# A change to a kernel

A Trainium2 kernel in Tile for eight cores. Each change is traced through the code before it is run; then its result is given, and at the end why.

## The inputs

From the reference program:

~~~python
D_MODEL = 1024
BATCH = 1
SEQ = 1024
DEPTH = 1
HEAD_DIM = 128
HEADS_PER_GROUP = 4
ATTN_PATTERNS = ((128, 1), (512, 4), (2048, 16))
N_ATTN_HEADS = HEADS_PER_GROUP * len(ATTN_PATTERNS)
ATTN_QKV_WIDTH = N_ATTN_HEADS * HEAD_DIM
ATTN_OUT_WIDTH = HEADS_PER_GROUP * HEAD_DIM
FOURIER_GROUPS = 4
FOURIER_GROUP_DIM = 128
FOURIER_WIDTH = FOURIER_GROUPS * FOURIER_GROUP_DIM
N_BRANCHES = 2
IN_WIDTH = 3 * ATTN_QKV_WIDTH + FOURIER_WIDTH + N_BRANCHES * D_MODEL
D_FF = 2752
NUM_BUCKETS = 32
MAX_EXACT = 8
MAX_DISTANCE = 1024
NEG_INF = -1e30
LN_EPS = 1e-5
ALPHA = (2 * DEPTH) ** 0.25
BETA = (8 * DEPTH) ** -0.25
kernel_name = "hybrid_dilated_attn_fnet_macaron_encoder"
_drawn_inputs = setup_float32
def setup_float32(seed: int = 0) -> dict:
    key = jax.random.key(0)
    ks = jax.random.split(key, 20)
    def nrm(k, shape, scale):
        return jax.random.normal(k, shape, jnp.float32) * scale
    D, F = D_MODEL, D_FF
    return {
        "x": nrm(ks[0], (BATCH, SEQ, D), 1.0),
        "ln1_g": 1.0 + nrm(ks[1], (DEPTH, D), 0.02),
        "ln1_b": nrm(ks[2], (DEPTH, D), 0.02),
        "ffn1_w_gate": nrm(ks[3], (DEPTH, D, F), D ** -0.5),
        "ffn1_w_up": nrm(ks[4], (DEPTH, D, F), D ** -0.5),
        "ffn1_w_down": nrm(ks[5], (DEPTH, F, D), F ** -0.5 * BETA),
        "w_in": nrm(ks[6], (DEPTH, D, IN_WIDTH), D ** -0.5),
        "b_in": nrm(ks[7], (DEPTH, IN_WIDTH), 0.02),
        "rel_bias": nrm(ks[8], (NUM_BUCKETS, N_ATTN_HEADS), 0.5),
        "w_proj_attn": nrm(ks[9], (DEPTH, ATTN_OUT_WIDTH, D), ATTN_OUT_WIDTH ** -0.5),
        "w_proj_fourier": nrm(ks[10], (DEPTH, FOURIER_WIDTH, D), FOURIER_WIDTH ** -0.5),
        "w_out": nrm(ks[11], (DEPTH, D, D), D ** -0.5 * BETA),
        "ln2_g": 1.0 + nrm(ks[12], (DEPTH, D), 0.02),
        "ln2_b": nrm(ks[13], (DEPTH, D), 0.02),
        "ffn2_w_gate": nrm(ks[14], (DEPTH, D, F), D ** -0.5),
        "ffn2_w_up": nrm(ks[15], (DEPTH, D, F), D ** -0.5),
        "ffn2_w_down": nrm(ks[16], (DEPTH, F, D), F ** -0.5 * BETA),
        "ln3_g": 1.0 + nrm(ks[17], (DEPTH, D), 0.02),
        "ln3_b": nrm(ks[18], (DEPTH, D), 0.02),
    }
def setup_float32(seed=0):
    import zlib
    import numpy as np
    out = dict(_drawn_inputs(seed))
    spreads = {}
    factors = {'ln1_b': 2.692,
     'b_in': 8.0,
     'rel_bias': 4.519,
     'ln2_g': 2.862,
     'ln2_b': 2.719,
     'ln3_g': 2.875,
     'ln3_b': 2.903}
    for name, (base, spread) in spreads.items():
        noise = np.random.default_rng([zlib.crc32(name.encode()), seed]).standard_normal(out[name].shape)
        drawn = base * np.exp(spread * noise) if base else spread * noise
        out[name] = __import__('jax').numpy.asarray(drawn.astype(out[name].dtype))
    for name, factor in factors.items():
        out[name] = (out[name] * factor).astype(out[name].dtype)
    return out
def setup_inputs():
    return {k: jnp.asarray(v).astype(jnp.bfloat16) for k, v in setup_float32(0).items()}
~~~

## The kernel

This version passes the check below.

~~~python
from contextlib import ExitStack
import math
import numpy as np
import ml_dtypes
import concourse.bass as bass
from concourse import mybir
from concourse.masks import make_identity
from concourse.replica_groups import get_cc_xor_peer_info
BF = mybir.dt.bfloat16
F32 = mybir.dt.float32
AF = mybir.ActivationFunctionType
ALU = mybir.AluOpType
AX = mybir.AxisListType
ALPHA = 2 ** 0.25
EPS = 1e-5
NEG = -1e30
SCALE = 128 ** -0.5
KB = 1024
NF = 1376
HALF = 0.5 / ALPHA
G8 = [list(range(8))]
def input_shard_spec():
    return {
        "ffn1_w_gate": (None, None, "hbm"),
        "ffn1_w_up": (None, None, "hbm"),
        "ffn1_w_down": (None, "hbm", None),
        "ffn2_w_gate": (None, None, "hbm"),
        "ffn2_w_up": (None, None, "hbm"),
        "ffn2_w_down": (None, "hbm", None),
    }
def _bucket(rel):
    rel = np.asarray(rel)
    n = np.abs(rel)
    nf = np.maximum(n, 1).astype(np.float32)
    large = 8 + (np.log(nf / np.float32(8)) / np.float32(math.log(128.0)) * np.float32(8)).astype(np.int32)
    large = np.minimum(large, 15)
    return (rel > 0).astype(np.int32) * 16 + np.where(n < 8, n, large)
def _bias_onehot():
    d = np.arange(-256, 256)
    out = np.zeros((2, 33, 10, 512), np.float32)
    for p in range(2):
        for v, u in enumerate((1, 2, 4, 5, 0, 1, 3, 4, 6, 7)):
            if u < 6:
                m = (u % 3) - 1
                off = 4 * d + 2 * m + (0 if u < 3 else 1 - 2 * p)
                ok = np.abs(off) <= 64
                rel = off
            elif u == 6:
                ok = np.abs(d) <= 64
                rel = 4 * d
            else:
                ok = d % 4 == 0
                rel = 16 * (d // 4)
            b = _bucket(rel)
            for i in range(512):
                out[p, b[i] if ok[i] else 32, v, i] = 1.0
    return out.reshape(2, 33, 10 * 512).astype(ml_dtypes.bfloat16)
def _dft_seq():
    out = np.zeros((2, 128, 4, 2, 512), np.float64)
    row = np.arange(128)
    S, h, a, s = np.meshgrid(np.arange(8), np.arange(2), np.arange(16), np.arange(2), indexing="ij")
    base = (512 * h + 64 * S + 4 * a + 2 * s).reshape(-1)
    for p in range(2):
        f = base + p
        for c in range(4):
            n = 4 * row + 2 * (c % 2) + (p if c < 2 else 1 - p)
            ang = 2 * np.pi * ((n[:, None] * f[None, :]) % 1024) / 1024
            out[p, :, c, 0] = np.cos(ang) / 32
            out[p, :, c, 1] = -np.sin(ang) / 32
    return out.reshape(2, 128, 4096).astype(np.float32).astype(ml_dtypes.bfloat16)
def _dft_dim():
    i = np.arange(128)
    ang = 2 * np.pi * ((i[:, None] * i[None, :]) % 128) / 128
    m = np.concatenate([np.cos(ang), np.sin(ang)], 1) / math.sqrt(128)
    return m.astype(np.float32).astype(ml_dtypes.bfloat16)
def kernel(tc, ins, outs):
    nc = tc.nc
    t_oneh = nc.inline_tensor(_bias_onehot(), name="t_oneh")
    t_seq = nc.inline_tensor(_dft_seq(), name="t_seq")
    t_dim = nc.inline_tensor(_dft_dim(), name="t_dim")
    t_flip = nc.inline_tensor(np.eye(128, dtype=np.float32)[::-1].astype(ml_dtypes.bfloat16), name="t_flip")
    t_sgn = nc.inline_tensor(np.repeat(np.array([[1.0], [-1.0]], np.float32), 128, 1).reshape(2, 128, 1), name="t_sgn")
    with (
        tc.sbuf_pool(name="pers", bufs=1) as pers,
        tc.sbuf_pool(name="main", bufs=1) as main,
        tc.psum_pool(name="ps", bufs=8) as pp,
        tc.tile_pool(name="dr", bufs=1, space=bass.MemoryType.DRAM) as dp,
        tc.manual_schedule(),
    ):
        _body(tc, nc, ins, outs, pers, main, pp, dp, t_oneh, t_seq, t_dim, t_flip, t_sgn)
def _body(tc, nc, ins, outs, pers, main, pp, dp, t_oneh, t_seq, t_dim, t_flip, t_sgn):
    x = ins["x"][0]
    w_in = ins["w_in"][0]
    b_in = ins["b_in"][0]
    out = outs[0][0]
    def M(name, shape, dt, off):
        return main.tile(shape, dt, name=name, offset=int(off * KB))
    def PS(dt=F32, cols=512):
        return pp.tile([128, cols], dt, name="mm", tag="mm")
    wz = pers.tile([128, 512], BF, name="wz")
    nc.vector.memset(wz[:], 0.0)
    vpar = nc.vector.partition_id() % 2
    def warm(n, cols=512):
        ps = PS()
        for i in range(n):
            nc.tensor.matmul(ps[:, 0:cols], lhsT=wz[:, 0:128], rhs=wz[:, 0:cols], start=True, stop=True)
    recent = []
    SYNC = mybir.DependencyInfo(mybir.DependencyClass.Sync, mybir.DependencyReason.DATA)
    holds = []
    def hold(trigger):
        holds.append(trigger)
    def load(out_ap, in_ap, depth=3):
        d = nc.sync.dma_start(out=out_ap, in_=in_ap)
        while holds:
            tc.add_manual_dep(d.ins, holds.pop().ins.name, SYNC, reason="exchange first")
        if len(recent) >= depth:
            tc.add_manual_dep(d.ins, recent[-depth].ins.name, SYNC, reason="bounded queue")
        recent.append(d)
    xT = M("xT", [128, 2, 8, 128], BF, 65)
    xr = M("xr", [128, 2, 1024], BF, 134)
    w1g = M("w1g", [128, 8, NF], BF, 0)
    w1u = M("w1u", [128, 8, NF], BF, 21.5)
    w1d = M("w1d", [128, 11, 1024], BF, 43)
    a1 = M("a1", [128, 11, 2, 128], BF, 128)
    g1v = ins["ffn1_w_gate"][0].rearrange("(k p) f -> p k f", p=128)
    u1v = ins["ffn1_w_up"][0].rearrange("(k p) f -> p k f", p=128)
    d1 = ins["ffn1_w_down"][0]
    GR1 = [(0, 1), (2, 3), (4, 5), (6, 7), (8, 9, 10)]
    def width(c):
        return min(128, NF - 128 * c)
    nc.scalar.dma_start(out=w1g[:, 0:4, 0:256], in_=g1v[:, 0:4, 0:256])
    nc.scalar.dma_start(out=w1u[:, 0:4, 0:256], in_=u1v[:, 0:4, 0:256])
    pid = nc.sync.partition_id()
    slot = pid // 2
    par = pid % 2
    xv = x.rearrange("(h S e t) d -> h e S t d", h=2, S=4, e=2)
    for h in range(2):
        for o in range(2):
            q = 64 * (h ^ o)
            nc.sync.dma_start(out=xr[q:q + 64, h], in_=xv[h, bass.ds(1 - par if o else par, 1), bass.ds(slot, 1)].rearrange("e S t d -> (e S t) d"))
    for w, v in ((w1g, g1v), (w1u, u1v)):
        load(w[:, 4:8, 0:256], v[:, 4:8, 0:256], 6)
    def load_up1(g):
        c0, c1 = 128 * GR1[g][0], min(NF, 128 * GR1[g][-1] + 128)
        load(w1g[:, :, c0:c1], g1v[:, :, c0:c1], 6)
        load(w1u[:, :, c0:c1], u1v[:, :, c0:c1], 6)
    def load_down1(g):
        for c in GR1[g]:
            n = width(c)
            load(w1d[0:n, c, :], d1[128 * c:128 * c + n], 6)
    for g in range(1, 4):
        load_up1(g)
        load_down1(g - 1)
    ident = pers.tile([128, 128], BF, name="ident")
    make_identity(nc, ident[:])
    perm = pers.tile([128, 128], BF, name="perm")
    nc.gpsimd.tensor_copy(out=perm[:].rearrange("t (o c a) -> t o c a", o=2, c=4), in_=ident[:].rearrange("t (o a c) -> t o c a", o=2, c=4))
    mhalf = pers.tile([128, 1], F32, name="mhalf")
    nc.gpsimd.memset(mhalf[:], -0.5)
    relb = pers.tile([33, 32], BF, name="relb")
    nc.gpsimd.memset(relb[0:32, :], 0.0)
    nc.gpsimd.memset(relb[32:33, :], NEG)
    gpid = nc.gpsimd.partition_id()
    gslot = gpid // 2
    rows = pers.tile([44, 128], BF, name="rows")
    b_dyn = b_in[0:5120].rearrange("(m s c) -> s m c", s=4, c=128)
    nc.gpsimd.dma_start(out=rows[0:10, :], in_=b_dyn[bass.ds(gslot, 1)].rearrange("s m c -> (s m) c"))
    nc.gpsimd.dma_start(out=rows[10:12, :], in_=b_in[5120:7168].rearrange("(r m c) -> r m c", r=8, c=128)[bass.ds(gpid, 1)].rearrange("r m c -> (r m) c"))
    for i, nm in enumerate(["ln1_g", "ln1_b", "ln2_g", "ln2_b"]):
        nc.gpsimd.dma_start(out=rows[12 + 8 * i:20 + 8 * i, :], in_=ins[nm][0].rearrange("(m c) -> m c", c=128))
    for g in range(3):
        nc.gpsimd.dma_start(out=relb[0:32, g:g + 1], in_=ins["rel_bias"][:, bass.ds(gslot + 4 * g, 1)])
    sgn = pers.tile([128, 1], F32, name="sgn")
    nc.gpsimd.dma_start(out=sgn[:], in_=t_sgn[bass.ds(gpid % 2, 1)].rearrange("a p c -> (a p) c"))
    oneh = M("oneh", [33, 5120], BF, 144)
    wq = M("wq", [128, 8, 10, 128], BF, 104)
    wq_src = w_in[:, 0:5120].rearrange("(k p) (m s c) -> s k p m c", p=128, s=4, c=128)
    def load_wq(ks):
        for k in ks:
            for m in (0, 5):
                load(wq[:, k, m:m + 5], wq_src[bass.ds(slot, 1), k, :, m:m + 5].rearrange("s p m c -> (s p) m c"))
    load_up1(4)
    load_down1(3)
    load_down1(4)
    load_wq((0,))
    wg = M("wg", [128, 8, 256], BF, 124)
    bvb = pers.tile([128, 3, 128], BF, name="bvb")
    def xpose(h):
        for u in range(2):
            tp = PS(BF, 1024)
            for i in range(4):
                k = 4 * u + i
                nc.tensor.transpose(tp[:, i * 128:(i + 1) * 128], xr[:, h, k * 128:(k + 1) * 128], ident[:])
            s = tp[:, 0:512].rearrange("d (x a c) -> d x c a", a=16, c=4)
            o = xT[:, h, 4 * u:4 * u + 4].rearrange("d k (o c a) -> d (k o) c a", c=4, a=16)
            if u == 0:
                nc.scalar.copy(out=o, in_=s)
            else:
                nc.vector.tensor_copy(out=o, in_=s)
    def act1(cs, hs, pss):
        w = 128 * len(hs)
        groups = [[c for c in cs if width(c) == 128], [c for c in cs if width(c) < 128]]
        for part in groups:
            if part:
                n = width(part[0])
                m = w * len(part)
                p0 = w * (part[0] - cs[0])
                sg = pers.tile([128, 512], BF, name="sg", tag="sg", bufs=3)
                nc.scalar.activation(out=sg[0:n, 0:m], in_=pss[0][0:n, p0:p0 + m], func=AF.Silu)
                nc.vector.scalar_tensor_tensor(
                    out=a1[0:n, part[0]:part[-1] + 1, hs[0]:hs[-1] + 1].rearrange("f c h t -> f c (h t)"),
                    in0=pss[1][0:n, p0:p0 + m].rearrange("f (c x) -> f c x", x=w), scalar=HALF,
                    in1=sg[0:n, 0:m].rearrange("f (c x) -> f c x", x=w), op0=ALU.mult, op1=ALU.mult)
    def up1(cs, hs):
        pss = [PS(), PS()]
        w = 128 * len(hs)
        for ps, wt in zip(pss, (w1g, w1u)):
            for i, c in enumerate(cs):
                n = width(c)
                for k in range(8):
                    nc.tensor.matmul(ps[0:n, w * i:w * i + w].rearrange("f (h t) -> f h t", t=128), lhsT=wt[:, k, 128 * c:128 * c + n],
                                     rhs=xT[:, hs[0]:hs[-1] + 1, k, :], start=k == 0, stop=k == 7)
        act1(cs, hs, pss)
    def up1_first():
        pss = [[PS() for _ in range(2)] for _ in range(2)]
        for u in range(2):
            for j, wt in enumerate((w1g, w1u)):
                for c in range(2):
                    for k in range(4 * u, 4 * u + 4):
                        nc.tensor.matmul(pss[c][j][:, 0:128], lhsT=wt[:, k, 128 * c:128 * c + 128], rhs=xT[:, 0, k, :], start=k == 0, stop=k == 7)
        for c in range(2):
            act1((c,), (0,), pss[c])
    yA = {}
    def down1(h, cs):
        if h not in yA:
            yA[h] = [PS(), PS()]
        for c in cs:
            n = width(c)
            for dh in range(2):
                last = nc.tensor.matmul(yA[h][dh][:], lhsT=a1[0:n, c, h, :], rhs=w1d[0:n, c, dh * 512:(dh + 1) * 512], start=c == 0, stop=c == 10)
            if c == 0:
                hp = slice(64 * h, 64 * h + 64)
                for dh in range(2):
                    nc.tensor.matmul(yA[h][dh][hp, :], lhsT=perm[hp, hp], rhs=xr[hp, h, 512 * dh:512 * dh + 512], start=False, stop=False)
        return last
    ysend1 = M("ysend1", [128, 1024], BF, 138)
    ypart1 = M("ypart1", [128, 1024], BF, 140)
    hall = [[M(f"hall{h}{u}", [128, 8, 256], BF, 72 + 8 * h + 4 * u) for u in range(2)] for h in range(2)]
    h1T = [pers.tile([128, 2, 2, 4, 2, 16], BF, name=f"h1T{h}") for h in range(2)]
    h1R = pers.tile([128, 8, 2, 16, 2, 2], BF, name="h1R")
    st1 = pers.tile([128, 4, 6], F32, name="st1", tag="st")
    z1 = pers.tile([128, 1024], BF, name="z1", tag="z", bufs=2)
    vec = pers.tile([128, 44], F32, name="vec")
    qb = pers.tile([128, 3], F32, name="qb")
    gb = pers.tile([128, 2], F32, name="gb")
    ub = pers.tile([128, 1], F32, name="ub")
    bias = M("bias", [128, 4, 1024], BF, 136)
    def params():
        vec_ps = PS(BF, 1024)
        nc.tensor.transpose(vec_ps[:, 0:44], rows[:], ident[0:44, 0:44])
        nc.vector.tensor_copy(out=vec[:], in_=vec_ps[:, 0:44])
        nc.vector.tensor_scalar(out=qb[:], in0=vec[:, 0:3], scalar1=SCALE, scalar2=None, op0=ALU.mult)
        nc.vector.tensor_scalar(out=gb[:], in0=vec[:, 10:12], scalar1=0.5, scalar2=None, op0=ALU.mult)
    def bias_vectors():
        bvec = M("bvec", [128, 3, 512], BF, 69)
        dsc = dp.tile([3, 12, 512], BF, name="dsc")
        for b in range(3):
            bp = PS()
            n = min(4, 10 - 4 * b)
            for j in range(n):
                v = 4 * b + j
                nc.tensor.matmul(bp[32 * j:32 * j + 32, :], lhsT=relb[:], rhs=oneh[:, v * 512:(v + 1) * 512], start=True, stop=True)
            nc.scalar.copy(out=bvec[0:32 * n, b, :], in_=bp[0:32 * n, :])
        for j in range(4):
            n = 3 if j < 2 else 2
            nc.sync.dma_start(out=dsc[:].rearrange("g (b j) c -> j g b c", j=4)[j, :, 0:n], in_=bvec[32 * j:32 * j + 3, 0:n, :])
        dbase = dsc[:]
        def toep(dst, head, v, dims, shift):
            ap = [[1, 128]] + dims
            s = bass.AP(tensor=dbase.tensor, offset=dbase.offset + head * 6144 + v * 512 + 129 + shift, ap=ap)
            nc.sync.dma_start(out=dst, in_=s)
        def tables():
            b2 = bias[:].rearrange("p (s h) c -> p h s c", h=2)
            for h in range(2):
                toep_half(b2, h)
        def toep_half(b2, h):
            gc, ec = (256, 448) if h == 0 else (320, 256)
            toep(b2[:, h, :, 0:256], 2, 9, [[0, 2], [1, 256]], -128 * h)
            toep(b2[:, h, :, gc:gc + 192], 1, 8, [[0, 2], [1, 192]], -64 * h)
            sh = 128 if h == 0 else -16
            for s in range(2):
                toep(b2[:, h, s, ec:ec + 64].rearrange("p (a b) -> p a b", a=4), 0, 4 * s, [[512, 4], [1, 16]], sh)
                toep(b2[:, h, s, 512:1024].rearrange("p (a b) -> p a b", a=4), 0, 4 * s, [[512, 4], [1, 128]], 0)
        return tables
    def to_pair(cc, dst, src, sem):
        for arm in tc.SwitchCoreId([mybir.EngineType.Pool], n=128):
            peer = get_cc_xor_peer_info(arm.logical, 1)
            cc.remote_dma(dst, src, remote_sem=sem, pid=peer.peer_pid, routing_id=peer.peer_routing_id, dma_engine_mask=peer.peer_dma_mask)
        cc.wait_inc(sem, 16, acquire=[dst])
    def rstd_of(mv, eps, hp):
        rs = pers.tile([128, 1], F32, name="rs", tag="rs", bufs=2)
        ve = pers.tile([128, 1], F32, name="ve", tag="ve", bufs=2)
        nc.gpsimd.tensor_scalar(out=ve[hp], in0=mv[hp, 1:2], scalar1=eps, scalar2=None, op0=ALU.add)
        nc.gpsimd.tensor_tensor(out=rs[hp], in0=ve[hp], in1=mhalf[hp], op=ALU.pow)
        return rs
    def neg_mean(mv, rs, hp):
        nm = pers.tile([128, 1], F32, name="nm", tag="nm", bufs=2)
        nc.vector.tensor_scalar(out=nm[hp], in0=mv[hp, 0:1], scalar1=rs[hp], scalar2=-1.0, op0=ALU.mult, op1=ALU.mult)
        return nm
    def aggr(st, n, hp):
        mv = pers.tile([128, 2], F32, name="mv", tag="mv", bufs=2)
        nc.vector.bn_aggr(out=mv[hp], in_=st[hp, 0:n, :].rearrange("p a b -> p (a b)"))
        return mv
    def send1(h, cc, sem):
        op = slice(64 - 64 * h, 128 - 64 * h)
        nc.scalar.copy(out=ysend1[op, 0:512], in_=yA[h][0][op, :])
        d = nc.vector.tensor_copy(out=ysend1[op, 512:1024], in_=yA[h][1][op, :])
        to_pair(cc, ypart1[64 * h:64 * h + 64], ysend1[op], sem)
        return d
    y1 = pers.tile([128, 1024], F32, name="y1", tag="y")
    def add1(h):
        hp = slice(64 * h, 64 * h + 64)
        for dh in range(2):
            c = slice(512 * dh, 512 * dh + 512)
            nc.vector.tensor_tensor(out=y1[hp, c], in0=yA[h][dh][hp, :], in1=ypart1[hp, c], op=ALU.add)
            nc.vector.bn_stats(out=st1[hp, dh, :], in_=y1[hp, c])
    def norm1(h):
        hp = slice(64 * h, 64 * h + 64)
        mv = aggr(st1, 2, hp)
        rs = rstd_of(mv, EPS / ALPHA ** 2, hp)
        nm = neg_mean(mv, rs, hp)
        nc.scalar.activation(out=z1[hp, 0:512], in_=y1[hp, 0:512], func=AF.Identity, bias=nm[hp], scale=rs[hp])
        nc.vector.tensor_scalar(out=z1[hp, 512:1024], in0=y1[hp, 512:1024], scalar1=mv[hp, 0:1], scalar2=rs[hp], op0=ALU.subtract, op1=ALU.mult)
    def trans1(h, gather):
        hp = slice(64 * h, 64 * h + 64)
        tps = []
        for u in range(2):
            tp = PS(BF, 1024)
            for i in range(4):
                k = 4 * u + i
                nc.tensor.transpose(tp[:, i * 64:(i + 1) * 64], z1[hp, k * 128:(k + 1) * 128], ident[hp, hp])
            tps.append(tp)
        for u in range(2):
            for i in range(4):
                k = 4 * u + i
                s = tps[u][:, i * 64:(i + 1) * 64].rearrange("d (s p a) -> d p s a", s=2, p=2)
                if u == 0:
                    nc.scalar.activation(out=h1T[h][:, u, :, i], in_=s, func=AF.Identity, bias=vec[:, 20 + k:21 + k], scale=vec[:, 12 + k:13 + k])
                else:
                    nc.vector.tensor_scalar(out=h1T[h][:, u, :, i], in0=s, scalar1=vec[:, 12 + k:13 + k], scalar2=vec[:, 20 + k:21 + k], op0=ALU.mult, op1=ALU.add)
            gather(h, u)
        for u in range(2):
            for p in range(2):
                nc.gpsimd.tensor_copy(out=h1R[:, 4 * u:4 * u + 4, h, :, :, p].rearrange("d k a s -> d k s a"), in_=h1T[h][:, u, p])
    ownk = [M(f"ownk{h}", [128, 8, 2, 128], BF, 88 + 8 * h) for h in range(2)]
    othk = [M(f"othk{h}", [128, 8, 2, 128], BF, 92 + 8 * h) for h in range(2)]
    def split(h, o, u):
        dst, q = ((ownk[h], vpar), (othk[h], 1 - vpar))[o]
        nc.vector.tensor_copy(
            out=dst[:, 4 * u:4 * u + 4].rearrange("d k s (r a) -> d (k s) r a", a=16),
            in_=hall[h][u][:, :, bass.ds(q * 128, 128)].rearrange("d r (x a) -> d x r a", a=16))
    QT = M("QT", [128, 3, 2, 256], BF, 160)
    KT = M("KT", [128, 2, 2, 256], BF, 163)
    Vo = M("Vo", [128, 2, 2, 256], BF, 167)
    kvo = [M(f"kvo{h}", [128, 4, 128], BF, 165 + h) for h in range(2)]
    kvx = [M(f"kvx{h}", [128, 4, 128], BF, 169 + h) for h in range(2)]
    def k_dst(h, g):
        return kvo[h][:, 0:2] if g == 0 else KT[:, g - 1, :, 128 * h:128 * h + 128]
    gsend = M("gsend", [128, 8, 2, 2, 2, 16, 2], BF, 152)
    gT = M("gT", [128, 8, 2, 2, 64], BF, 156)
    def proj_T(m, src):
        ps = PS()
        for k in range(8):
            nc.tensor.matmul(ps[:, 0:256], lhsT=wq[:, k, m, :], rhs=src[:, k].rearrange("d s l -> d (s l)"), start=k == 0, stop=k == 7)
        return ps[:, 0:256].rearrange("e (s l) -> e s l", s=2)
    def q_view(a):
        return bass.AP(tensor=a.tensor, offset=a.offset + 127, ap=[list(a.ap[0]), [128, 2], [-1, 128]])
    def QK2(h, gs):
        tiles = [(m, PS()) for g in gs for m in (g, 3 + g)]
        for u in range(2):
            for m, ps in tiles:
                for k in range(4 * u, 4 * u + 4):
                    nc.tensor.matmul(ps[:, 0:256], lhsT=wq[:, k, m, :], rhs=ownk[h][:, k].rearrange("d s l -> d (s l)"), start=k == 0, stop=k == 7)
        for m, ps in tiles:
            v = ps[:, 0:256].rearrange("e (s l) -> e s l", s=2)
            if m < 3:
                nc.scalar.activation(out=QT[:, m, :, 128 * h:128 * h + 128], in_=q_view(v), func=AF.Identity, bias=qb[:, m:m + 1], scale=SCALE)
            else:
                nc.scalar.activation(out=k_dst(h, m - 3), in_=v, func=AF.Identity, bias=vec[:, m:m + 1])
    def V(h, s):
        V_add(h, s, V_mm(h, s))
    def V_mm(h, s):
        ps = PS()
        for k in range(8):
            nc.tensor.matmul(ps[:, 0:384], lhsT=ownk[h][:, k, s, :], rhs=wq[:, k, 6:9, :].rearrange("d m c -> d (m c)"), start=k == 0, stop=k == 7)
        return ps
    def V_add(h, s, ps):
        nc.vector.tensor_tensor(out=kvo[h][:, 2 + s], in0=ps[:, 0:128], in1=bvb[:, 0, :], op=ALU.add)
        nc.vector.tensor_tensor(out=Vo[:, s, h], in0=ps[:, 128:384], in1=bvb[:, 1:3].rearrange("p a b -> p (a b)"), op=ALU.add)
    def gates(h, i):
        ps = PS()
        for o, src in enumerate((ownk[h], othk[h])):
            for k in range(8):
                nc.tensor.matmul(ps[:, 256 * o:256 * o + 256], lhsT=wg[:, k, 128 * i:128 * i + 128], rhs=src[:, k].rearrange("d s l -> d (s l)"), start=k == 0, stop=k == 7)
        for o in range(2):
            nc.scalar.activation(
                out=gsend[:, :, i, o, h].rearrange("d r a s -> d s r a"),
                in_=ps[:, 256 * o:256 * o + 256].rearrange("d (s r a) -> d s r a", s=2, a=16),
                func=AF.Tanh, bias=gb[:, i:i + 1], scale=0.5)
    VE = [pers.tile([128, 2, 128], BF, name=f"VE{h}") for h in range(2)]
    def edges(h):
        r0 = 0 if h == 0 else 112
        eb = 64 if h == 0 else 0
        for s in range(2):
            nc.gpsimd.dma_start(out=VE[h][eb + 16 * s:eb + 16 * s + 16], in_=kvo[1 - h][r0:r0 + 16, 2 + s].unsqueeze(1).broadcast_to((16, 2, 128)))
            nc.gpsimd.dma_start(out=VE[h][eb + 32 + 16 * s:eb + 48 + 16 * s], in_=kvx[1 - h][r0:r0 + 16, 2 + s].unsqueeze(1).broadcast_to((16, 2, 128)))
        nc.gpsimd.tensor_copy(out=VE[h][64 * h:64 * h + 64], in_=Vo[64 * h:64 * h + 64, :, 1 - h, 0:128])
    wpa = M("wpa", [128, 4, 1024], BF, 0)
    wpf = M("wpf", [128, 4, 1024], BF, 8)
    wo = M("wo", [128, 8, 1024], BF, 16)
    def load_proj(w, nm):
        for i in range(w.shape[1]):
            load(w[:, i], ins[nm][0][128 * i:128 * i + 128])
    with tc.collective(replica_groups=G8, shared_outs=[t[:] for t in (ypart1, *hall[0], *hall[1], kvx[0])], sems=7) as cc:
        def gather(h, u):
            sem = cc.sems[2 + 2 * h + u]
            n = cc.remote_dma_broadcast_einops(hall[h][u][:], h1T[h][:, u].rearrange("d p k s a -> d (p k s a)"), remote_sem=sem, repeat="R p f -> S p R f")
            cc.wait_inc(sem, n, acquire=[hall[h][u][:]])
        warm(8)
        xpose(0)
        xpose(1)
        up1_first()
        up1(GR1[0], (1,))
        up1(GR1[1], (0, 1))
        down1(0, GR1[0])
        up1(GR1[2], (0, 1))
        down1(0, GR1[1])
        up1(GR1[3], (0,))
        down1(0, GR1[2])
        up1(GR1[4], (0,))
        down1(0, GR1[3])
        down1(0, GR1[4])
        hold(send1(0, cc, cc.sems[0]))
        load_wq(range(1, 8))
        load(oneh[:], t_oneh[bass.ds(par, 1)].rearrange("a p c -> (a p) c"))
        up1(GR1[3], (1,))
        add1(0)
        norm1(0)
        up1((8,), (1,))
        up1((9, 10), (1,))
        params()
        down1(1, range(0, 3))
        trans1(0, gather)
        down1(1, range(3, 11))
        send1(1, cc, cc.sems[1])
        flip = pers.tile([128, 128], BF, name="flip")
        nc.sync.dma_start(out=flip[:], in_=t_flip[:, :])
        dimm = pers.tile([128, 256], BF, name="dimm")
        nc.sync.dma_start(out=dimm[:], in_=t_dim[:, :])
        load(bvb[:], b_dyn[bass.ds(slot, 1), 6:9, :].broadcast_to((128, 3, 128)))
        load(wg[:], w_in[:, 5120:7168].rearrange("(k p) (r c) -> r p k c", p=128, r=8)[bass.ds(pid, 1)].rearrange("r p k c -> (r p) k c"))
        load_proj(wpa, "w_proj_attn")
        load_proj(wpf, "w_proj_fourier")
        for u in range(2):
            for o in range(2):
                split(0, o, u)
        nc.vector.scalar_tensor_tensor(out=ub[:], in0=sgn[:], scalar=1.0, in1=vec[:, 9:10], op0=ALU.add, op1=ALU.mult)
        QK2(0, (0, 2))
        add1(1)
        norm1(1)
        tables = bias_vectors()
        V(0, 0)
        QK2(0, (1,))
        trans1(1, gather)
        hold(cc.last_trigger)
        tables()
        load_proj(wo, "w_out")
        V(0, 1)
        to_pair(cc, kvx[0][:], kvo[0][:], cc.sems[6])
    w2g = M("w2g", [128, 8, NF], BF, 40)
    w2u = [M("w2ua", [128, 4, NF], BF, 61.5), M("w2ub", [128, 4, NF], BF, 88)]
    w2d = M("w2d", [128, 11, 1024], BF, 104)
    g2 = ins["ffn2_w_gate"][0].rearrange("(k p) f -> p k f", p=128)
    u2 = ins["ffn2_w_up"][0].rearrange("(k p) f -> p k f", p=128)
    d2 = ins["ffn2_w_down"][0]
    def load_up2(t, src, k0):
        for k in range(t.shape[1]):
            load(t[:, k], src[:, k0 + k])
    def load_down2():
        for c in range(11):
            n = min(128, NF - 128 * c)
            load(w2d[0:n, c, :], d2[128 * c:128 * c + n])
    arecv = [M(f"arecv{i}", [128, 8, 64], BF, 37 + i) for i in range(2)]
    stack2 = ExitStack()
    cc = stack2.enter_context(tc.collective(replica_groups=G8, shared_outs=[gT[:], arecv[0][:], arecv[1][:], kvx[1][:]], sems=5))
    edges(1)
    gates(0, 0)
    gates(0, 1)
    for u in range(2):
        for o in range(2):
            split(1, o, u)
    lnb = pers.tile([128, 2, 1024], BF, name="lnb")
    seq = M("seq", [128, 4, 2, 512], BF, 128)
    for i in range(4):
        load(seq[:, i].rearrange("p b c -> p (b c)"), t_seq[bass.ds(par, 1), :, 1024 * i:1024 * i + 1024].rearrange("a p c -> (a p) c"))
    load_up2(w2g, g2, 0)
    load_up2(w2u[0], u2, 0)
    for i, nm in enumerate(["ln3_g", "ln3_b"]):
        load(lnb[:, i, :], ins[nm][0:1, :].broadcast_to((128, 1024)))
    hs = [M(f"hs{i}", [128, 8, 256], BF, 144 + 4 * i) for i in range(2)]
    def make_hs(i):
        v = (ownk, othk)[i]
        f = lambda t: t[:].rearrange("p k s l -> p (k s l)")
        hf = hs[i][:].rearrange("p k l -> p (k l)")
        nc.vector.tensor_scalar(out=hf, in0=f(v[1]), scalar1=sgn[:], scalar2=None, op0=ALU.mult)
        nc.vector.tensor_tensor(out=hf, in0=hf, in1=f(v[0]), op=ALU.add)
    QK2(1, (0,))
    to_pair(cc, kvx[1][:, 0:2], kvo[1][:, 0:2], cc.sems[3])
    make_hs(0)
    make_hs(1)
    QK2(1, (2, 1))
    uT = M("uT", [128, 512], BF, 32)
    ucs = M("ucs", [128, 4, 256], BF, 33)
    asend = M("asend", [128, 8, 2, 16, 2], BF, 35)
    fsend = M("fsend", [128, 8, 64], BF, 36)
    def four_u():
        ups = PS()
        for i in range(2):
            for k in range(8):
                nc.tensor.matmul(ups[:, 256 * i:256 * i + 256], lhsT=wq[:, k, 9, :], rhs=hs[i][:, k, :], start=k == 0, stop=k == 7)
        nc.scalar.activation(out=uT[:], in_=ups[:], func=AF.Identity, bias=ub[:])
    def four_dim():
        for i in range(2):
            ps = PS()
            for j in range(2):
                c = 2 * i + j
                nc.tensor.matmul(ps[:, 256 * j:256 * j + 256], lhsT=uT[:, c * 128:c * 128 + 128], rhs=dimm[:], start=True, stop=True)
            (nc.vector.tensor_copy if i == 0 else nc.scalar.copy)(out=ucs[:, 2 * i:2 * i + 2].rearrange("p a b -> p (a b)"), in_=ps[:])
    def four_seq():
        fps = PS()
        for c in range(4):
            for j in range(2):
                nc.tensor.matmul(fps[:], lhsT=ucs[:, c, 128 * j:128 * j + 128], rhs=seq[:, c, j, :], start=c == 0 and j == 0, stop=c == 3 and j == 1)
        nc.scalar.mul(fsend[:].rearrange("m r c -> m (r c)"), fps[:], HALF)
    TL = [(0, 0), (1, 0), (0, 1), (1, 1)]
    live = {}
    def scores(t):
        s, h = TL[t]
        q = [QT[:, g, s, 128 * h:128 * h + 128] for g in range(3)]
        pa = PS()
        pb = PS()
        e0 = 0 if h == 0 else 112
        gc, ec = (256, 448) if h == 0 else (320, 256)
        nc.tensor.matmul(pa[:, 0:256], lhsT=q[2], rhs=KT[:, 1, s, :], start=True, stop=True)
        nc.tensor.matmul(pa[:, gc:gc + 192], lhsT=q[1], rhs=KT[:, 0, s, 64 * h:64 * h + 192], start=True, stop=True)
        nc.tensor.matmul(pa[:, ec:ec + 32].rearrange("q (a b) -> q a b", a=2), lhsT=q[0], rhs=kvo[1 - h][:, 0:2, e0:e0 + 16], start=True, stop=True)
        nc.tensor.matmul(pa[:, ec + 32:ec + 64].rearrange("q (a b) -> q a b", a=2), lhsT=q[0], rhs=kvx[1 - h][:, 0:2, e0:e0 + 16], start=True, stop=True)
        nc.tensor.matmul(pb[:, 0:256].rearrange("q (a b) -> q a b", a=2), lhsT=q[0], rhs=kvo[h][:, 0:2], start=True, stop=True)
        nc.tensor.matmul(pb[:, 256:512].rearrange("q (a b) -> q a b", a=2), lhsT=q[0], rhs=kvx[h][:, 0:2], start=True, stop=True)
        live[t] = (pa, pb)
    def sm_max(t):
        s, h = TL[t]
        pa, pb = live[t]
        b = bias[:, 2 * s + h]
        m1 = pers.tile([128, 1], F32, name="m1", tag="m1", bufs=2)
        m2 = pers.tile([128, 1], F32, name="m2", tag="m2", bufs=2)
        nc.vector.tensor_tensor_reduce(out=pa[:], in0=pa[:], in1=b[:, 0:512], scale=1.0, scalar=-3e38, op0=ALU.add, op1=ALU.max, accum_out=m1[:])
        nc.vector.tensor_tensor_reduce(out=pb[:], in0=pb[:], in1=b[:, 512:1024], scale=1.0, scalar=m1[:], op0=ALU.add, op1=ALU.max, accum_out=m2[:])
        nm = pers.tile([128, 1], F32, name="nmx", tag="nmx", bufs=2)
        nc.vector.tensor_scalar(out=nm[:], in0=m2[:], scalar1=-1.0, scalar2=None, op0=ALU.mult)
        live[t] = pa, pb, nm
    def sm_exp(t):
        pa, pb, nm = live[t]
        P = M(f"P{t}", [128, 1024], BF, 80 + 2 * (t % 2))
        den = pers.tile([128, 2], F32, name="den", tag="den", bufs=2)
        nc.scalar.activation(out=P[:, 0:512], in_=pa[:], func=AF.Exp, bias=nm[:], accum_out=den[:, 0:1])
        nc.scalar.activation(out=P[:, 512:1024], in_=pb[:], func=AF.Exp, bias=nm[:], accum_out=den[:, 1:2])
        live[t] = P, den
    def sm2(t):
        P, den = live[t]
        rd = pers.tile([128, 1], F32, name="rd", tag="rd", bufs=2)
        nc.vector.tensor_tensor(out=rd[:], in0=den[:, 0:1], in1=den[:, 1:2], op=ALU.add)
        nc.vector.reciprocal(out=rd[:], in_=rd[:])
        nc.vector.tensor_scalar(out=P[:], in0=P[:], scalar1=rd[:], scalar2=None, op0=ALU.mult)
        live[t] = P
    def transp(t):
        P = live[t]
        PT = M(f"PT{t}", [128, 1024], BF, 84 + 2 * (t % 2))
        for u in range(2):
            tp = PS(BF, 1024)
            for i in range(4):
                c0 = 512 * u + 128 * i
                nc.tensor.transpose(tp[:, i * 128:(i + 1) * 128], P[:, c0:c0 + 128], flip[:])
            (nc.vector.tensor_copy if u == 0 else nc.scalar.copy)(out=PT[:, 512 * u:512 * u + 512], in_=tp[:, 0:512])
        live[t] = PT
    def pv(t):
        s, h = TL[t]
        PT = live[t]
        ch = [Vo[:, s, 0, 128:256], Vo[:, s, 1, 128:256]]
        ch += [Vo[:, s, 0, 0:128], VE[0][:, s, :]] if h == 0 else [VE[1][:, s, :], Vo[:, s, 1, 0:128]]
        ch += [kvo[h][:, 2 + i] for i in range(2)] + [kvx[h][:, 2 + i] for i in range(2)]
        po = PS()
        for i, v in enumerate(ch):
            nc.tensor.matmul(po[:, 0:128], lhsT=v, rhs=PT[:, 128 * i:128 * i + 128], start=i == 0, stop=i == 7)
        nc.scalar.mul(asend[:, :, h, :, s], po[:, 0:128].rearrange("e (r a) -> e r a", a=16), HALF)
    V(1, 0)
    V(1, 1)
    to_pair(cc, kvx[1][:, 2:4], kvo[1][:, 2:4], cc.sems[4])
    scores(0)
    scores(1)
    scores(2)
    sm_max(0)
    sm_exp(0)
    sm_max(1)
    sm_exp(1)
    edges(0)
    gates(1, 0)
    sm2(0)
    sm_max(2)
    transp(0)
    sm_exp(2)
    sm2(1)
    def exch(i, dst, src):
        n = cc.remote_dma_broadcast_einops(dst, src, remote_sem=cc.sems[i], rearrange="R p S f -> S p R f")
        cc.wait_inc(cc.sems[i], n, acquire=[dst])
    scores(3)
    gates(1, 1)
    exch(0, gT[:].rearrange("d r i o x -> d r (i o x)"), gsend[:].rearrange("d r i o h a s -> d r (i o h a s)"))
    sm_max(3)
    transp(1)
    sm_exp(3)
    pv(0)
    sm2(2)
    four_u()
    transp(2)
    pv(1)
    sm2(3)
    transp(3)
    pv(2)
    four_dim()
    pv(3)
    exch(1, arecv[0][:], asend[:].rearrange("e r h a s -> e r (h a s)"))
    four_seq()
    exch(2, arecv[1][:], fsend[:])
    stack2.close()
    load_up2(w2u[1], u2, 4)
    load_down2()
    mT = M("mT", [128, 8, 128], BF, 160)
    pr = {}
    def project(b):
        w = (wpa, wpf)[b]
        for c4 in range(2):
            ps = PS()
            for i in range(4):
                c = 4 * c4 + i
                for j in range(4):
                    nc.tensor.matmul(
                        ps[:, i * 128:(i + 1) * 128].rearrange("d (x p) -> d p x", p=2),
                        lhsT=w[:, j, c * 128:(c + 1) * 128], rhs=arecv[b][:, 2 * j:2 * j + 2, :], start=j == 0, stop=j == 3)
            pr[b, c4] = ps
    gN = M("gN", [128, 16, 128], BF, 152)
    for e in range(2):
        for o in range(2):
            nc.vector.tensor_scalar(
                out=gN[:].rearrange("d (r e i) (x p) -> d e p r i x", e=2, i=2, p=2)[:, e, o ^ e],
                in0=gT[:].rearrange("d (r e) i o x -> d e o r i x", e=2)[:, e, o],
                scalar1=1.0, scalar2=None, op0=ALU.add)
    def gated(b, c4):
        m = M(f"m{b}{c4}", [128, 512], BF, 162 + 2 * b + c4)
        nc.vector.tensor_tensor(out=m[:], in0=pr[b, c4][:], in1=gN[:, 8 * b + 4 * c4:8 * b + 4 * c4 + 4].rearrange("d c x -> d (c x)"), op=ALU.mult)
        return m
    h2B = M("h2B", [128, 2, 8, 128], BF, 166)
    ysend = M("ysend", [128, 1024], BF, 150)
    ypart = M("ypart", [128, 1024], BF, 128)
    fin = M("fin", [128, 7, 1024], BF, 73)
    nc.gpsimd.memset(fin[:], 0.0)
    ov = out.rearrange("(h r i) d -> h i r d", h=2, r=8)
    PIECES = [(0, 256), (256, 512), (512, 1024)]
    stack = ExitStack()
    cc = stack.enter_context(tc.collective(replica_groups=G8, shared_outs=[h2B[:], fin[:], ypart[:]], sems=5))
    y2 = [PS(), PS(), PS()]
    YC2 = [(0, 512), (512, 768), (768, 1024)]
    h1Rv = h1R[:].rearrange("d k h a s p -> d k (h a s p)")
    for k in range(8):
        b = max(0, k // 2 - 1)
        c = 128 * k - YC2[b][0]
        nc.tensor.matmul(y2[b][:, c:c + 128], lhsT=h1Rv[:, k, :], rhs=ident[:], start=c == 0, stop=False)
    project(0)
    ma = [gated(0, c4) for c4 in range(2)]
    project(1)
    for c4 in range(2):
        mb = gated(1, c4)
        nc.vector.tensor_tensor(out=mT[:, 4 * c4:4 * c4 + 4].rearrange("p a b -> p (a b)"), in0=ma[c4][:], in1=mb[:], op=ALU.add)
    ALLP = slice(0, 128)
    st2 = pers.tile([128, 4, 6], F32, name="st2", tag="st")
    def out2(b, cs):
        c0, c1 = YC2[b]
        for c in cs:
            nc.tensor.matmul(y2[b][:, 0:c1 - c0], lhsT=mT[:, c, :], rhs=wo[:, c, c0:c1], start=False, stop=c == 7)
        if cs[-1] == 7:
            for c in range(c0, c1, 256):
                nc.vector.bn_stats(out=st2[:, c // 256, :], in_=y2[b][:, c - c0:c - c0 + 256])
    for b in range(3):
        out2(b, range(4))
    for b in range(3):
        out2(b, range(4, 8))
    warm(9)
    mv2 = aggr(st2, 4, ALLP)
    rs2 = rstd_of(mv2, EPS / ALPHA ** 2, ALLP)
    nm2 = neg_mean(mv2, rs2, ALLP)
    z2 = pers.tile([128, 1024], BF, name="z2", tag="z", bufs=2)
    nc.scalar.activation(out=z2[:, 0:512], in_=y2[0][:], func=AF.Identity, bias=nm2[:], scale=rs2[:])
    for b in (1, 2):
        nc.vector.tensor_scalar(out=z2[:, 256 * b + 256:256 * b + 512], in0=y2[b][:, 0:256], scalar1=mv2[:, 0:1], scalar2=rs2[:], op0=ALU.subtract, op1=ALU.mult)
    h2T = h2B[:, 0]
    for u, ks in enumerate(((0, 1, 2, 3), (4, 5, 6, 7))):
        tp = PS(BF, 1024)
        for i, k in enumerate(ks):
            nc.tensor.transpose(tp[:, i * 128:(i + 1) * 128], z2[:, k * 128:(k + 1) * 128], ident[:])
        for i, k in enumerate(ks):
            s = tp[:, i * 128:(i + 1) * 128]
            if u == 0:
                nc.scalar.activation(out=h2T[:, k, :], in_=s, func=AF.Identity, bias=vec[:, 36 + k:37 + k], scale=vec[:, 28 + k:29 + k])
            else:
                nc.vector.tensor_scalar(out=h2T[:, k, :], in0=s, scalar1=vec[:, 28 + k:29 + k], scalar2=vec[:, 36 + k:37 + k], op0=ALU.mult, op1=ALU.add)
    to_pair(cc, h2B[:, 1], h2B[:, 0], cc.sems[3])
    a2 = M("a2", [128, 11, 2, 128], BF, 144)
    y3 = [PS(), PS()]
    y3p = [PS(), PS()]
    def keep(acc, k, first):
        c = 128 * k - (0 if k < 4 else 512 if k < 6 else 768)
        nc.tensor.matmul(acc[:, c:c + 128], lhsT=h2T[:, k, :], rhs=ident[:], start=first, stop=False)
    def up2_first():
        for n, k in enumerate((0, 4, 1, 5, 2, 6, 3, 7)):
            if k < 6:
                keep(y3[k // 4], k, k % 4 == 0)
            for j, ps in enumerate(first[0]):
                w = w2g[:, k] if j == 0 else w2u[k // 4][:, k % 4]
                nc.tensor.matmul(ps[:, 0:128], lhsT=w[:, 0:128], rhs=h2B[:, 0, k, :], start=n == 0, stop=n == 7)
    def up2(cs, pss, t0, t1, i0=0):
        for j, ps in enumerate(pss):
            for i, c in list(enumerate(cs))[i0:]:
                n = width(c)
                for k in range(8):
                    w = w2g[:, k] if j == 0 else w2u[k // 4][:, k % 4]
                    o = ps[0:n, 256 * i + 128 * t0:256 * i + 128 * t1]
                    if t1 - t0 == 2:
                        o = o.rearrange("f (t x) -> f t x", t=2)
                        r = h2B[:, :, k, :]
                    else:
                        r = h2B[:, t0, k, :]
                    nc.tensor.matmul(o, lhsT=w[:, 128 * c:128 * c + n], rhs=r, start=k == 0, stop=k == 7)
    def act2(cs, pss):
        n = width(cs[0])
        m = 256 * len(cs)
        sg = pers.tile([128, 512], BF, name="sg2", tag="sg", bufs=3)
        nc.scalar.activation(out=sg[0:n, 0:m], in_=pss[0][0:n, 0:m], func=AF.Silu)
        nc.vector.scalar_tensor_tensor(
            out=a2[0:n, cs[0]:cs[-1] + 1].rearrange("p a t b -> p (a t b)"),
            in0=pss[1][0:n, 0:m], scalar=HALF, in1=sg[0:n, 0:m], op0=ALU.mult, op1=ALU.mult)
    def down2(acc, t, cs, dhs, last):
        for c in cs:
            n = width(c)
            for dh in dhs:
                nc.tensor.matmul(acc[dh][:], lhsT=a2[0:n, c, t, :], rhs=w2d[0:n, c, dh * 512:(dh + 1) * 512],
                                 start=t == 1 and c == 0, stop=last and c == 10)
    Y3C = [(0, 512), (512, 768), (768, 1024)]
    def down_own(b, cs):
        c0, c1 = Y3C[b]
        for c in cs:
            n = width(c)
            nc.tensor.matmul(y3[b][:, 0:c1 - c0], lhsT=a2[0:n, c, 0, :], rhs=w2d[0:n, c, c0:c1], start=False, stop=False)
    GR = [(0, 1), (2, 3), (4, 5), (6, 7), (8, 9), (10,)]
    if True:
        first = [[PS(), PS()] for _ in range(2)]
        for t in range(2):
            for i in range(2):
                if t == 0 and i == 0:
                    up2_first()
                up2(GR[i], first[i], t, t + 1, 1 if t == 0 and i == 0 else 0)
                if t == 1:
                    act2(GR[i], first[i])
        for gi in range(2, 6):
            pss = [PS(), PS()]
            up2(GR[gi], pss, 0, 2)
            act2(GR[gi], pss)
            down2(y3p, 1, GR[gi - 2], (0, 1), True)
        down2(y3p, 1, GR[4], (0, 1), True)
        down_own(0, GR[0])
        down_own(1, GR[0])
        down2(y3p, 1, GR[5], (0, 1), True)
        nc.scalar.copy(out=ysend[:, 0:512], in_=y3p[0][:])
        nc.vector.tensor_copy(out=ysend[:, 512:1024], in_=y3p[1][:])
        to_pair(cc, ypart[:], ysend[:], cc.sems[4])
        st3 = pers.tile([128, 4, 6], F32, name="st3", tag="st3")
        def add_pair(b):
            c0, c1 = Y3C[b]
            nc.tensor.matmul(y3[b][:, 0:c1 - c0], lhsT=ident[:], rhs=ypart[:, c0:c1], start=False, stop=True)
            for c in range(c0, c1, 256):
                nc.vector.bn_stats(out=st3[:, c // 256, :], in_=y3[b][:, c - c0:c - c0 + 256])
        down_own(0, range(2, 11))
        y3.append(PS())
        keep(y3[2], 6, True)
        keep(y3[2], 7, False)
        down_own(2, range(0, 4))
        add_pair(0)
        down_own(1, range(2, 11))
        add_pair(1)
        down_own(2, range(4, 11))
        add_pair(2)
        mv3 = aggr(st3, 4, ALLP)
        rs3 = rstd_of(mv3, EPS / ALPHA ** 2, ALLP)
        z3 = pers.tile([128, 1024], BF, name="z3", tag="z", bufs=2)
        tt = pers.tile([128, 512], F32, name="tt", tag="y")
        u3 = pers.tile([128, 512], BF, name="u3", tag="sg", bufs=3)
        for c in (0, 256):
            nc.vector.scalar_tensor_tensor(out=tt[:, c:c + 256], in0=y3[0][:, c:c + 256], scalar=mv3[:, 0:1], in1=lnb[:, 0, c:c + 256], op0=ALU.subtract, op1=ALU.mult)
        nm3 = neg_mean(mv3, rs3, ALLP)
        nc.scalar.activation(out=u3[:, 0:256], in_=y3[1][:, 0:256], func=AF.Identity, bias=nm3[:], scale=rs3[:])
        nc.scalar.activation(out=u3[:, 256:512], in_=y3[2][:, 0:256], func=AF.Identity, bias=nm3[:], scale=rs3[:])
        for c in (0, 256):
            nc.vector.scalar_tensor_tensor(out=z3[:, c:c + 256], in0=tt[:, c:c + 256], scalar=rs3[:], in1=lnb[:, 1, c:c + 256], op0=ALU.mult, op1=ALU.add)
        nc.vector.tensor_tensor(out=u3[:], in0=u3[:], in1=lnb[:, 0, 512:1024], op=ALU.mult)
        nc.vector.tensor_tensor(out=z3[:, 512:1024], in0=u3[:], in1=lnb[:, 1, 512:1024], op=ALU.add)
        for arm in tc.SwitchCoreId([mybir.EngineType.Pool], n=128):
            rank = arm.logical % 8
            if rank == 0:
                cc.wait_entry_barrier(synchronizes=[fin[:]])
            for dh, (c0, c1) in enumerate(PIECES):
                cs = slice(c0, c1)
                if rank:
                    peer = get_cc_xor_peer_info(arm.logical, rank)
                    cc.remote_dma(fin[:, rank - 1, cs], z3[:, cs], remote_sem=cc.sems[dh], pid=peer.peer_pid,
                                  routing_id=peer.peer_routing_id, dma_engine_mask=peer.peer_dma_mask)
                else:
                    n = sum(get_cc_xor_peer_info(arm.logical + r, r).peer_dma_mask.bit_count() for r in range(1, 8))
                    cc.wait_inc(cc.sems[dh], n, acquire=[fin[:, :, cs]])
    stack.close()
    for c0 in (0, 512):
        for h in range(2):
            nc.scalar.dma_start(out=ov[h, :, 0, c0:c0 + 512], in_=z3[64 * h:64 * h + 64, c0:c0 + 512])
    for c0, c1 in PIECES:
        cs = slice(c0, c1)
        for h in range(2):
            (nc.sync, nc.scalar)[h].dma_start(out=ov[h, :, 1:8, cs], in_=fin[64 * h:64 * h + 64, :, cs])
~~~

## The check

Each version is built for the chip and then run in the instruction-level simulator with its race detector on. The run must end, and the outputs must be finite and agree with the reference within bounds. A version can fail by a data race, a semaphore race, a deadlock, NaN or inf, wrong values, a read of memory that it has not written, or a refusal by the build. The simulator fills memory that was never written with NaN and refuses most reads of bytes that still belong to an earlier tile. Tile gives a tile its slot at its first write; tiles of one tag take their slots in the order in which the code first writes them, while other ready work may be reordered; a deadlock over slots is found when the kernel is built.

## Change 1, to the kernel above

~~~diff
--- before.py
+++ after.py
@@ -175,14 +175,11 @@
     oneh = M("oneh", [33, 5120], BF, 144)
     wq = M("wq", [128, 8, 10, 128], BF, 104)
     wq_src = w_in[:, 0:5120].rearrange("(k p) (m s c) -> s k p m c", p=128, s=4, c=128)
-    def load_wq(ks):
-        for k in ks:
-            for m in (0, 5):
-                load(wq[:, k, m:m + 5], wq_src[bass.ds(slot, 1), k, :, m:m + 5].rearrange("s p m c -> (s p) m c"))
-    load_up1(4)
-    load_down1(3)
-    load_down1(4)
-    load_wq((0,))
+    def load_wq(ms):
+        for u in range(2):
+            for m in ms:
+                load(wq[:, 4 * u:4 * u + 4, m, :], wq_src[bass.ds(slot, 1), 4 * u:4 * u + 4, :, m, :].rearrange("s k p c -> p (s k) c"))
+    load_wq((0, 3))
     wg = M("wg", [128, 8, 256], BF, 124)
     bvb = pers.tile([128, 3, 128], BF, name="bvb")
     def xpose(h):
@@ -441,8 +438,9 @@
         down1(0, GR1[3])
         down1(0, GR1[4])
         hold(send1(0, cc, cc.sems[0]))
-        load_wq(range(1, 8))
-        load(oneh[:], t_oneh[bass.ds(par, 1)].rearrange("a p c -> (a p) c"))
+        load_wq((2, 5))
+        load(bvb[:], b_dyn[bass.ds(slot, 1), 6:9, :].broadcast_to((128, 3, 128)))
+        load_wq((6, 7, 8))
         up1(GR1[3], (1,))
         add1(0)
         norm1(0)
@@ -451,14 +449,17 @@
         params()
         down1(1, range(0, 3))
         trans1(0, gather)
+        hold(cc.last_trigger)
+        load_wq((1, 4))
         down1(1, range(3, 11))
-        send1(1, cc, cc.sems[1])
+        hold(send1(1, cc, cc.sems[1]))
+        load(oneh[:], t_oneh[bass.ds(par, 1)].rearrange("a p c -> (a p) c"))
         flip = pers.tile([128, 128], BF, name="flip")
         nc.sync.dma_start(out=flip[:], in_=t_flip[:, :])
         dimm = pers.tile([128, 256], BF, name="dimm")
         nc.sync.dma_start(out=dimm[:], in_=t_dim[:, :])
-        load(bvb[:], b_dyn[bass.ds(slot, 1), 6:9, :].broadcast_to((128, 3, 128)))
         load(wg[:], w_in[:, 5120:7168].rearrange("(k p) (r c) -> r p k c", p=128, r=8)[bass.ds(pid, 1)].rearrange("r p k c -> (r p) k c"))
+        load_wq((9,))
         load_proj(wpa, "w_proj_attn")
         load_proj(wpf, "w_proj_fourier")
         for u in range(2):
@@ -483,9 +484,9 @@
     g2 = ins["ffn2_w_gate"][0].rearrange("(k p) f -> p k f", p=128)
     u2 = ins["ffn2_w_up"][0].rearrange("(k p) f -> p k f", p=128)
     d2 = ins["ffn2_w_down"][0]
-    def load_up2(t, src, k0):
-        for k in range(t.shape[1]):
-            load(t[:, k], src[:, k0 + k])
+    def load_up2(t, src, ks, k0=0):
+        for k in ks:
+            load(t[:, k - k0], src[:, k])
     def load_down2():
         for c in range(11):
             n = min(128, NF - 128 * c)
@@ -503,10 +504,7 @@
     seq = M("seq", [128, 4, 2, 512], BF, 128)
     for i in range(4):
         load(seq[:, i].rearrange("p b c -> p (b c)"), t_seq[bass.ds(par, 1), :, 1024 * i:1024 * i + 1024].rearrange("a p c -> (a p) c"))
-    load_up2(w2g, g2, 0)
-    load_up2(w2u[0], u2, 0)
-    for i, nm in enumerate(["ln3_g", "ln3_b"]):
-        load(lnb[:, i, :], ins[nm][0:1, :].broadcast_to((128, 1024)))
+    load_up2(w2g, g2, range(0, 5))
     hs = [M(f"hs{i}", [128, 8, 256], BF, 144 + 4 * i) for i in range(2)]
     def make_hs(i):
         v = (ownk, othk)[i]
@@ -615,6 +613,7 @@
     sm_exp(1)
     edges(0)
     gates(1, 0)
+    gates(1, 1)
     sm2(0)
     sm_max(2)
     transp(0)
@@ -624,7 +623,6 @@
         n = cc.remote_dma_broadcast_einops(dst, src, remote_sem=cc.sems[i], rearrange="R p S f -> S p R f")
         cc.wait_inc(cc.sems[i], n, acquire=[dst])
     scores(3)
-    gates(1, 1)
     exch(0, gT[:].rearrange("d r i o x -> d r (i o x)"), gsend[:].rearrange("d r i o h a s -> d r (i o h a s)"))
     sm_max(3)
     transp(1)
@@ -635,15 +633,22 @@
     transp(2)
     pv(1)
     sm2(3)
+    four_dim()
     transp(3)
     pv(2)
-    four_dim()
     pv(3)
     exch(1, arecv[0][:], asend[:].rearrange("e r h a s -> e r (h a s)"))
+    hold(cc.last_trigger)
+    load_up2(w2g, g2, (5, 6))
     four_seq()
     exch(2, arecv[1][:], fsend[:])
     stack2.close()
-    load_up2(w2u[1], u2, 4)
+    hold(cc.last_trigger)
+    load_up2(w2g, g2, (7,))
+    load_up2(w2u[0], u2, range(4))
+    for i, nm in enumerate(["ln3_g", "ln3_b"]):
+        load(lnb[:, i, :], ins[nm][0:1, :].broadcast_to((128, 1024)))
+    load_up2(w2u[1], u2, range(4, 8), 4)
     load_down2()
     mT = M("mT", [128, 8, 128], BF, 160)
     pr = {}
~~~

### Trace

1. The diff, hunk by hunk.
- Hunk 1: `load_wq` now takes a list of `m` and loads `wq[:, 4u:4u+4, m, :]` per half `u`. The calls `load_up1(4)`, `load_down1(3)` and `load_down1(4)` are removed. `load_wq((0,))` becomes `load_wq((0, 3))`. Touches `wq`, `w1g`, `w1u`, `w1d`.
- Hunk 2: after `send1(0, ...)`, the loads are `wq` m = 2, 5, then `bvb`, then `wq` m = 6, 7, 8. The `oneh` load leaves this place.
- Hunk 3: a `hold(cc.last_trigger)` and `wq` m = 1, 4 after `trans1(0, gather)`; `send1(1, ...)` is held; `oneh` is loaded after it; the old `bvb` load is removed; `wq` m = 9 is loaded after `wg`.
- Hunk 4: `load_up2` takes `ks` and `k0`.
- Hunk 5: only `w2g` k = 0..4 is loaded early; the `w2u[0]` and `lnb` loads leave.
- Hunks 6 and 7: `gates(1, 1)` moves from after `scores(3)` to directly after `gates(1, 0)`. Touches `gsend` and PSUM tag `mm`.
- Hunk 8: `four_dim()` moves ahead of `transp(3)`; two holds are added; `w2g` k = 5, 6, 7, `w2u[0]`, `lnb` and `w2u[1]` are loaded late.

2. Who writes `w1g`, `w1u` and `w1d` after hunk 1? The remaining writers are these:
- `nc.scalar.dma_start(out=w1g[:, 0:4, 0:256], ...)` and the same for `w1u`.
- `load(w[:, 4:8, 0:256], v[:, 4:8, 0:256], 6)` for both.
- The loop `for g in range(1, 4): load_up1(g); load_down1(g - 1)`.

With `GR1 = [(0, 1), (2, 3), (4, 5), (6, 7), (8, 9, 10)]` the loop gives:
- g = 1: up columns 256..512, down chunks 0, 1.
- g = 2: up columns 512..768, down chunks 2, 3.
- g = 3: up columns 768..1024, down chunks 4, 5.

`load_up1(4)` covered columns 1024..min(1376, 1408) = 1376. `load_down1(3)` and `load_down1(4)` covered chunks 6..10. No added line in the diff calls either function, and the loop bound `range(1, 4)` is outside every hunk. Columns 1024..1376 of `w1g` and `w1u`, and chunks 6..10 of `w1d`, have no writer.

3. Who reads those bytes? The call order in the first collective is `up1_first()`, `up1(GR1[0], (1,))`, `up1(GR1[1], (0, 1))`, `down1(0, GR1[0])`, `up1(GR1[2], (0, 1))`, `down1(0, GR1[1])`, `up1(GR1[3], (0,))`, `down1(0, GR1[2])`. These read up columns below 1024 and down chunks 0..5, all loaded. Next is `up1(GR1[4], (0,))`: c = 8, `width` 128, `lhsT=wt[:, k, 128 * c:128 * c + n]` is `w1g[:, 0, 1024:1152]`. Chunk 10 reads 1280..1376. None of it was written. Then `down1(0, GR1[3])` reads `rhs=w1d[0:n, c, ...]` for c = 6, 7, and `down1(0, GR1[4])` for c = 8, 9, 10, also unwritten.

4. What do the bytes hold at that read? `w1g` sits at 0..22016 bytes (8 × 1376 × 2), `w1u` at 22016..44032, `w1d` at 43 KiB..65 KiB. The tiles that share these offsets (`wpa` at 0, `wpf` at 8, `wo` at 16, `uT`, `ucs`, `asend`, `fsend`, `arecv`, `w2g` at 40, `w2u[0]` at 61.5) are all written later in the program. No earlier tile owned the range, so the bytes were never written. The tiles themselves have had a first write through their other columns, so each has its place. The first bad access is the TensorE read of `w1g[:, 0, 1024:1152]`. With NaN fill, the PSUM columns of `pss[0]` become NaN, then `sg`, `a1[:, 8:11, 0]`, `yA[0]`, `y1`, `z1` and, through `gather`, every core's activations. The read precedes the NaN it produces.

5. The new `load_wq` shapes. `wq_src` is `s k p m c` = [4, 8, 128, 10, 128]. The slice `[ds(slot, 1), 4u:4u+4, :, m, :]` is [1, 4, 128, 128], and `"s k p c -> p (s k) c"` gives [128, 4, 128]. The destination `wq[:, 4u:4u+4, m, :]` is [128, 4, 128], partitions in dim 0, with contiguous runs of 256 bytes. It is a plain bf16 copy on the sync queue: 128 × 4 = 512 runs over 16 engines, 32 each. The merge of `s` with `k` joins a dim of size 1; how `rearrange` treats the dynamic offset is not printed.

6. Coverage of `wq`. The calls load m = 0, 3; 2, 5; 6, 7, 8; 1, 4; 9, which is all ten, each for k = 0..7. The first reader is `QK2(0, (0, 2))` with m = 0, 3, 2, 5. `V(0, 0)` reads 6:9 and `bvb`, `QK2(0, (1,))` reads 1, 4, and `four_u` reads 9. Every load is traced before its reader. `wq` keeps 104..124 KiB.

7. The moved `oneh` load, 144..154 KiB on 33 partitions, still comes before `bias_vectors()`. It is clear of `ypart1` (140..142). `gsend` at 152 is first written in `gates(0, 0)`, after those reads.

8. Do the new holds close a cycle? `load_wq((1, 4))` waits on the trigger of `gather(0, 1)`, which needs `h1T[0]`, produced without any later sync load. `oneh` waits on the copy in `send1(1, ...)`, which needs `down1(1, ...)`. `load_up2(w2g, g2, (5, 6))` waits on the trigger of `exch(1, ...)`, which needs `pv(3)`; `four_seq` needs `seq`, loaded earlier. `w2g` k = 7 waits on the trigger of `exch(2, ...)`, taken after `stack2.close()`; whether `cc.last_trigger` is valid after the close is decided in lines that are not printed. Each trigger depends only on loads issued before the held one.

9. `load_up2` indices. `w2g` gets k = 0..4, 5, 6, 7. `w2u[0]` gets `t[:, 0..3]` from source k = 0..3. `w2u[1]` gets `t[:, k - 4]` for k = 4..7. All are traced before `up2_first`, and `lnb` before the last norm. `w2u[0]` spans 61.5..72.25 KiB, below `fin` at 73; its overlap with `hall[0][0]` at 72 was last read by `split(0, ...)`, far earlier.

10. PSUM tag `mm`, 8 slots. At `gates(1, 0)` the tiles of `scores(0)` and `scores(1)` have had their last reader in `sm_exp`; the two of `scores(2)` stay live. Two gate tiles make four. `gates(1, 1)` reads `wg`, `ownk[1]`, `othk[1]`, all written, and `gsend[:, :, 1, o, 1]` is complete before `exch(0, ...)`. `four_dim()` reads `uT`, written by `four_u()` four calls earlier, and takes two slots released by its own copies.

11. Weighing. Steps 5 to 10 find no fault in the printed lines, with two builder details left unseen. Steps 2 to 4 find a fault that holds on every schedule and every core: the read of `w1g` columns 1024..1376 in `up1(GR1[4], (0,))`, followed by `w1u` and `w1d` chunks 6..10. The first event is a read of memory never written; NaN in the output is its consequence and is the second-ranked way for it to show. The version is expected to fail by that read.

Verdict before the run: it reads memory that it has not written, or goes out of bounds (chance of passing: 2 in 100).

### Result

The version read memory that it had not written, or went out of bounds.

~~~text
concourse.bass_interp.WorkerFailure: Worker process crashed during simulation: 1 (exit code 1), 2 (exit code 1), 3 (exit code 1), 4 (exit code 1), 5 (exit code 1), 6 (exit code 1), 7 (exit code 1), 8 (exit code 1)
Worker 1 raised RuntimeError: Attempt to read data for sbuf tensor w1g_113 (id: 9) accessed memory that's uninitialized
(The other workers' errors are in this exception's `raised`, and on stderr.)
~~~

## Trying a fix

Steps 2 to 4 already name this fault: the message's `w1g_113` is `w1g`, whose columns 1024 to 1376 lost their writer with `load_up1(4)`; workers 1 to 8 all fail. The `w1u` columns and `w1d` chunks 6 to 10 share the slip, so all three calls return.

~~~diff
--- before.py
+++ after.py
@@ -180,4 +180,7 @@
             for m in ms:
                 load(wq[:, 4 * u:4 * u + 4, m, :], wq_src[bass.ds(slot, 1), 4 * u:4 * u + 4, :, m, :].rearrange("s k p c -> p (s k) c"))
+    load_up1(4)
+    load_down1(3)
+    load_down1(4)
     load_wq((0, 3))
     wg = M("wg", [128, 8, 256], BF, 124)
~~~

The three calls complete `w1g`, `w1u` and all 11 chunks of `w1d` before their readers, at the place where the passing kernel had them; they take no new space. The new `wq` order and the moved loads stay. What the first fault may have hidden is the rearrangement in `load_wq` and the hold on `cc.last_trigger` after `stack2.close()`; both built, so a pass is likely. Chance of passing: 88 in 100.

The patched version passed the check.

The run confirms the cause: with the three calls back, the version passes with its race detector on; it was not run on a chip. The patch cures the fault, since every column of `w1g` and `w1u` and every chunk of `w1d` has its writer again. It gives up no other line of the change: the new `wq` order, the holds and the moved loads stay. They passed together; no run tested one hunk alone.

## Why change 1 failed

A plain matmul's read of weight bytes that nothing has written is refused; the rule comes from the check. Before the change the three dropped calls were the only writers of columns 1024 to 1376 of `w1g` and `w1u` and of chunks 6 to 10 of `w1d`. On a chip the harm is real too: 352 of 1376 hidden columns per core would be computed from whatever SBUF held, and 608 of the 1376 rows of the down weights would be read from it as well.

The trace in hindsight. Steps 2 and 3 decided it, and they hold: the list of remaining writers left a range uncovered, and the call order gave the first tile read there. The other unwritten ranges that step 3 names are not in the printed message, which gives worker 1's error alone; the patched version writes them too. Steps 5 and 8 rested on unprinted builder lines: the `"s k p c -> p (s k) c"` merge with a dynamic offset, and `cc.last_trigger` after `stack2.close()`. The patched version keeps both, so the build and the simulator accept them.

To carry over. When a hunk rewrites a helper and its call, check each neighbouring line that the hunk removes. For a weight tile loaded in groups, list the column and chunk ranges that the remaining calls write and compare them with the ranges that the matmuls read.
